# A change to a kernel

A Trainium2 kernel in Tile. Each change is traced through the code before it is run; then its result is given, and at the end why.

## The inputs

From the reference program:

~~~python
D_MODEL = 2048
BATCH = 1
SEQ = 256
DEPTH = 1
N_META = 16
CHUNK = 64
MIX_WIDTH = D_MODEL
GLA_WIDTH = MIX_WIDTH // 2
POOL_WIDTH = MIX_WIDTH - GLA_WIDTH
GLA_HEADS = 4
GLA_DV = GLA_WIDTH // GLA_HEADS
GLA_DK = GLA_DV // 2
GLA_KW = GLA_HEADS * GLA_DK
GATE_RANK = 16
GATE_TAU = 16.0
POOL_WINDOWS = (2, 4, 8, 16)
POOL_GROUPS = len(POOL_WINDOWS)
POOL_GC = POOL_WIDTH // POOL_GROUPS
D_FF = 4 * D_MODEL
EPS = 1e-6
SPLIT_POINTS = (
    GLA_KW,
    2 * GLA_KW,
    2 * GLA_KW + GLA_WIDTH,
    2 * GLA_KW + 2 * GLA_WIDTH,
    2 * GLA_KW + 2 * GLA_WIDTH + GATE_RANK,
)
D_IN = 2 * GLA_KW + 2 * GLA_WIDTH + GATE_RANK + POOL_WIDTH
kernel_name = "hybrid_gla_multiscale_pool_meta"
_drawn_inputs = setup_inputs
def setup_inputs(seed: int = 0) -> dict:
    key = jax.random.key(seed)
    ks = jax.random.split(key, 16)
    f32 = jnp.float32
    nrm = lambda k, shape, s: jax.random.normal(k, shape, f32) * s
    return {
        "x": nrm(ks[0], (BATCH, SEQ, D_MODEL), 1.0),
        "meta_tokens": nrm(ks[1], (N_META, D_MODEL), 1.0),
        "norm1_w": 1.0 + nrm(ks[2], (DEPTH, D_MODEL), 0.02),
        "w_in": nrm(ks[3], (DEPTH, D_MODEL, D_IN), D_MODEL ** -0.5),
        "gate_w2": nrm(ks[4], (DEPTH, GATE_RANK, GLA_KW), GATE_RANK ** -0.5),
        "gate_b": nrm(ks[5], (DEPTH, GLA_KW), 0.1),
        "gla_norm_w": 1.0 + nrm(ks[6], (DEPTH, GLA_DV), 0.02),
        "pool_w": nrm(ks[7], (DEPTH, POOL_GROUPS, POOL_GC, POOL_GC), POOL_GC ** -0.5),
        "pool_scale": 1.0 + nrm(ks[8], (DEPTH, POOL_WIDTH), 0.1),
        "w_out": nrm(ks[9], (DEPTH, MIX_WIDTH, D_MODEL), MIX_WIDTH ** -0.5),
        "norm2_w": 1.0 + nrm(ks[10], (DEPTH, D_MODEL), 0.02),
        "mlp_w1": nrm(ks[11], (DEPTH, D_MODEL, D_FF), D_MODEL ** -0.5),
        "mlp_w2": nrm(ks[12], (DEPTH, D_FF, D_MODEL), D_FF ** -0.5),
        "final_norm_w": 1.0 + nrm(ks[13], (D_MODEL,), 0.02),
    }
def setup_inputs(seed=0):
    import zlib
    import numpy as np
    out = dict(_drawn_inputs(seed))
    spreads = {}
    factors = {'norm1_w': 3.012,
     'gate_b': 3.486,
     'gla_norm_w': 20.308,
     'norm2_w': 10.806,
     'final_norm_w': 21.343,
     'pool_scale': 3.202}
    for name, (base, spread) in spreads.items():
        noise = np.random.default_rng([zlib.crc32(name.encode()), seed]).standard_normal(out[name].shape)
        drawn = base * np.exp(spread * noise) if base else spread * noise
        out[name] = __import__('jax').numpy.asarray(drawn.astype(out[name].dtype))
    for name, factor in factors.items():
        out[name] = (out[name] * factor).astype(out[name].dtype)
    return out
~~~

## The kernel

This version passes the check below.

~~~python
from contextlib import ExitStack
import concourse.bass as bass
import concourse.tile as tile
from concourse import mybir
from concourse._compat import with_exitstack
F32 = mybir.dt.float32
F32R = mybir.dt.float32r
I32 = mybir.dt.int32
AF = mybir.ActivationFunctionType
ALU = mybir.AluOpType
PSUM = bass.MemoryType.PSUM
P = 128
D = 2048
KD = D // P
S = 256
NT = S // P
META = 16
L = META + S
H = 4
DK = 128
DV = 256
RANK = 16
FF = 4 * D
GROUPS = 8
EPS = 1e-6
MAGIC = 0x5F3759DF
C_TRI, C_AFH, C_AFT, C_AFM, C_ID, C_ONE, C_MASK = 0, 128, 192, 320, 416, 544, 672
N_TRI, N_CONST = 416, 800
REP = 6
@with_exitstack
def hybrid_gla_pool_kernel(
    ctx: ExitStack,
    tc: tile.TileContext,
    wts: bass.AP,
    xT: bass.AP,
    x: bass.AP,
    meta: bass.AP,
    w_glr: bass.AP,
    gate_w2: bass.AP,
    rows: bass.AP,
    cols: bass.AP,
    pool_w: bass.AP,
    const: bass.AP,
    out: bass.AP,
):
    nc = tc.nc
    act, dve, pe = nc.scalar, nc.vector, nc.tensor
    cp = ctx.enter_context(tc.tile_pool(name="cp", bufs=1))
    mp = ctx.enter_context(tc.tile_pool(name="mp", bufs=4))
    rawp = ctx.enter_context(tc.tile_pool(name="rawp", bufs=4))
    hip = ctx.enter_context(tc.tile_pool(name="hip", bufs=4))
    lop = ctx.enter_context(tc.tile_pool(name="lop", bufs=4))
    banks = ctx.enter_context(ExitStack())
    accp = banks.enter_context(tc.tile_pool(name="accp", bufs=4, space=PSUM))
    gpp = banks.enter_context(tc.tile_pool(name="gpp", bufs=4, space=PSUM))
    gstack = ctx.enter_context(ExitStack())
    big = gstack.enter_context(tc.tile_pool(name="big", bufs=1))
    gt = gstack.enter_context(tc.tile_pool(name="gt", bufs=4))
    gq = gstack.enter_context(tc.tile_pool(name="gq", bufs=1))
    def acc():
        return accp.tile([P, 512], F32, tag="acc", name="acc")
    def gp():
        return gpp.tile([P, 512], F32, tag="gp", name="gp")
    def split(raw, hi, lo):
        act.copy(out=hi, in_=raw)
        last_lo[:] = [dve.tensor_tensor(out=lo, in0=raw, in1=hi.bitcast(F32), op=ALU.subtract)]
    last_lo = []
    side = []
    def idle():
        pass
    riders = []
    def run_side():
        while side:
            f = side.pop(0)
            f()
            if f not in riders:
                break
    def raw_chunk(ci, parts=1):
        raw = rawp.tile([P, 2048], F32, tag="raw", name="raw")
        n = 2048 // parts
        for i in range(parts):
            nc.sync.dma_start(out=raw[:, i * n : (i + 1) * n], in_=wts[ci, :, i * n : (i + 1) * n])
        return raw
    def halves(raw):
        res = []
        for hf in range(2):
            hi = hip.tile([P, 1024], F32R, tag="hi", name="hi")
            lo = lop.tile([P, 1024], F32R, tag="lo", name="lo")
            split(raw[:, hf * 1024 : (hf + 1) * 1024], hi, lo)
            res.append((hi, lo))
        return res
    cst = cp.tile([P, N_CONST], F32, name="cst")
    ident = cst[:, C_ID : C_ID + P]
    col = cp.tile([P, 24], F32, name="col")
    n2, psc = col[:, 0:16], col[:, 16:24]
    one = cp.tile([P, 1], F32, name="one")
    dve.memset(one, 1.0)
    warm = cp.tile([P, 512], mybir.dt.bfloat16, name="warm")
    dve.memset(warm, 1.0)
    ps = gp()
    for _ in range(9):
        pe.matmul(ps, warm[:, :P], warm, start=True, stop=True)
    u_hi = big.tile([P, KD, L], F32R, tag="u_hi", name="u_hi")
    u_lo = big.tile([P, KD, L], F32R, tag="u_lo", name="u_lo")
    def load_x(k0, n, eng=nc.sync):
        st = mp.tile([P, 4, L + 1], F32, tag="m", name="xTs")
        eng.dma_start(out=st[:, :n], in_=xT[:, k0 : k0 + n, :])
        return st
    x_first = [load_x(k, 1, act) for k in range(2)]
    warm = cp.tile([P, 1], F32, name="warm1")
    act.activation(warm, one, AF.Exp)
    def make_u(k, st):
        w = st[:, L : L + 1]
        act.activation(u_hi[:, k, :], st[:, :L], AF.Copy, scale=w)
        dve.scalar_tensor_tensor(
            out=u_lo[:, k, :], in0=st[:, :L], scalar=w,
            in1=u_hi[:, k, :].bitcast(F32), op0=ALU.mult, op1=ALU.subtract,
        )
    early = gq.tile([P, 768], F32, tag="gw0", name="early")
    glr_raw, gb = early[:, 512:], early[:, :512]
    g2 = gq.tile([96, 512], F32, tag="gw1", name="g2")
    g2r = gq.tile([96, 512], F32R, name="g2r")
    gnw = gq.tile([P, DV], F32, name="gnw")
    def rsqrt(dst, ssq, n, parts, w):
        v = cp.tile([P, w], F32, tag="rs_v", name="rs_v", bufs=2)[:parts]
        a = cp.tile([P, w], F32, tag="rs_a", name="rs_a", bufs=2)[:parts]
        dve.tensor_scalar(out=v, in0=ssq, scalar1=1.0 / n, scalar2=EPS, op0=ALU.mult, op1=ALU.add)
        dve.tensor_scalar(
            out=dst.bitcast(I32), in0=v.bitcast(I32), scalar1=-0.5, scalar2=float(MAGIC),
            op0=ALU.mult, op1=ALU.add,
        )
        for _ in range(3):
            dve.tensor_tensor(out=a, in0=v, in1=dst, op=ALU.mult)
            dve.scalar_tensor_tensor(out=a, in0=a, scalar=-0.5, in1=dst, op0=ALU.mult, op1=ALU.mult)
            dve.scalar_tensor_tensor(out=dst, in0=a, scalar=1.5, in1=dst, op0=ALU.add, op1=ALU.mult)
    ssq1 = cp.tile([P, 3], F32, name="ssq1")
    dve.memset(ssq1, 1.0)
    rstd = cp.tile([P, 3], F32, name="rstd")
    rbc = cp.tile([P, L], F32, name="rbc")
    xn = {}
    def rms1_load(t):
        xn[t] = mp.tile([P, D], F32, tag="m", name="xn")
        nc.sync.dma_start(out=xn[t] if t < 2 else xn[t][:META], in_=x[:, t, :] if t < 2 else meta)
    def rms1_sum(t):
        v = xn[t] if t < 2 else xn[t][:META]
        act.activation(v, v, AF.Square, accum_out=ssq1[: P if t < 2 else META, t : t + 1])
    def rms1_end():
        rsqrt(rstd, ssq1, D, P, 3)
    def rms1_rows():
        ps = gp()
        for t in range(3):
            n = P if t < 2 else META
            o = META + t * P if t < 2 else 0
            dg = gt.tile([P, P], F32, tag="sm", name="dg")
            dve.tensor_scalar(
                out=dg[:n, :n], in0=ident[:n, :n], scalar1=rstd[:n, t : t + 1], scalar2=None, op0=ALU.mult
            )
            pe.matmul(ps[:, o : o + n], cst[:n, C_ONE : C_ONE + P], dg[:n, :n], start=True, stop=True)
        dve.tensor_copy(out=rbc, in_=ps[:, :L])
    def ws_strip(raws, lo_t, side=None):
        n = L - lo_t
        ps = [acc(), acc()]
        for c, raw in enumerate(raws):
            if callable(raw):
                raw = raw()
            for hf, (hi, lo) in enumerate(halves(raw)):
                for j in range(4):
                    k = c * 8 + hf * 4 + j
                    for m in range(2):
                        o = ps[m][:, :n]
                        cs = slice(j * 256 + m * P, j * 256 + (m + 1) * P)
                        pe.matmul(o, hi[:, cs], u_hi[:, k, lo_t:L], start=k == 0, stop=False)
                        pe.matmul(o, hi[:, cs], u_lo[:, k, lo_t:L], start=False, stop=False)
                        pe.matmul(o, lo[:, cs], u_hi[:, k, lo_t:L], start=False, stop=k == KD - 1)
                run_side()
        return [p[:, :n] for p in ps]
    def as_chunk(ps, ci, a_hi, a_lo, off, ks, k0, first, last):
        hs = halves(raw_chunk(ci))
        for j in range(4):
            hi, lo = hs[j // 2]
            cs = slice((j % 2) * 512, (j % 2 + 1) * 512)
            k = k0 + j
            for t in range(NT):
                ts = slice(off + t * P, off + (t + 1) * P)
                st, sp = first and j == 0, last and j == 3
                pe.matmul(ps[t], a_hi[:, k, ts], hi[:, cs], start=st, stop=False)
                pe.matmul(ps[t], a_hi[:, k, ts], lo[:, cs], start=False, stop=False)
                pe.matmul(ps[t], a_lo[:, k, ts], hi[:, cs], start=False, stop=sp)
            if j % 2:
                run_side()
    kp = [acc() for _ in range(H)]
    for c in range(4):
        raw = rawp.tile([P, 2048], F32, tag="raw", name="raw")
        xs = {}
        if c == 0:
            steps = ((0, 1), (1, 1), (2, 2))
        else:
            steps = ((0, 4),)
        for o, n in steps:
            st = x_first[o] if c == 0 and o < 2 else load_x(4 * c + o, n)
            for j in range(n):
                xs[o + j] = st[:, j]
            nc.sync.dma_start(
                out=raw[:, o * 512 : (o + n) * 512], in_=wts[c, :, o * 512 : (o + n) * 512]
            )
        w = []
        for hf in range(2):
            hi = hip.tile([P, 1024], F32R, tag="hi", name="hi")
            lo = lop.tile([P, 1024], F32R, tag="lo", name="lo")
            for j in (2 * hf, 2 * hf + 1):
                make_u(4 * c + j, xs[j])
                cs = slice((j % 2) * 512, (j % 2 + 1) * 512)
                split(raw[:, j * 512 : (j + 1) * 512], hi[:, cs], lo[:, cs])
            w.append((hi, lo))
        for jj in ((0,), (1,), (2, 3)) if c == 0 else ((0, 1), (2, 3)) if c < 3 else ((0, 1, 2, 3),):
            for m in range(H):
                for j in jj:
                    k = 4 * c + j
                    hi, lo = w[j // 2]
                    o = kp[m][:, :L]
                    cs = slice((j % 2) * 512 + m * P, (j % 2) * 512 + (m + 1) * P)
                    pe.matmul(o, hi[:, cs], u_hi[:, k, :], start=k == 0, stop=False)
                    pe.matmul(o, hi[:, cs], u_lo[:, k, :], start=False, stop=False)
                    pe.matmul(o, lo[:, cs], u_hi[:, k, :], start=False, stop=k == KD - 1)
    ci = 4
    nc.sync.dma_start(out=glr_raw, in_=w_glr)
    nc.sync.dma_start(out=cst, in_=const)
    nc.sync.dma_start(out=col, in_=cols)
    nc.sync.dma_start(out=g2, in_=gate_w2)
    nc.sync.dma_start(out=gb, in_=rows[:, 0:512].partition_broadcast(P))
    nc.sync.dma_start(out=gnw, in_=rows[:, 512:768].partition_broadcast(P))
    kT = [gq.tile([P, L], F32, name=f"kT{h}") for h in range(H)]
    for m in range(H):
        if m % 2:
            dve.tensor_copy(out=kT[m], in_=kp[m][:, :L])
        else:
            act.copy(out=kT[m], in_=kp[m][:, :L])
    def norm_k():
        for m in range(H):
            dve.tensor_tensor(out=kT[m], in0=kT[m], in1=rbc, op=ALU.mult)
            dve.tensor_tensor(out=kT[m][:, :META], in0=kT[m][:, :META], in1=rbc[:, :META], op=ALU.mult)
    def norm_k_late():
        rms1_rows()
        norm_k()
    cr = gq.tile([P, N_TRI], F32R, name="cr")
    act.copy(out=cr, in_=cst[:, :N_TRI])
    for t in range(3):
        side.append(lambda t=t: rms1_sum(t))
    side += [idle, rms1_end, idle, idle, norm_k_late]
    def first_loads():
        for t in range(3):
            rms1_load(t)
    side[:0] = [idle, idle, first_loads]
    def ws_next(lo_t=0):
        nonlocal ci
        a, b = ci, ci + 1
        ci += 2
        return ws_strip([lambda: raw_chunk(a), lambda: raw_chunk(b)], lo_t)
    gl = gq.tile([P, KD, 96], F32R, tag="vn2", name="gl")
    glr_v = glr_raw.rearrange("p (k c) -> p k c", c=RANK)
    for r in range(0, 96, 32):
        act.copy(out=gl[:, :, r : r + 16], in_=glr_v)
        dve.tensor_tensor(
            out=gl[:, :, r + 16 : r + 32], in0=glr_v, in1=gl[:, :, r : r + 16].bitcast(F32), op=ALU.subtract
        )
    act.copy(out=g2r, in_=g2)
    dve.tensor_tensor(out=g2r[32:64], in0=g2[32:64], in1=g2r[32:64].bitcast(F32), op=ALU.subtract)
    ps = acc()
    for k in range(KD):
        pe.matmul(ps[:96, :L], gl[:, k, :], u_hi[:, k, :], start=k == 0, stop=False)
        pe.matmul(ps[:96, :L], gl[:, k, :], u_lo[:, k, :], start=False, stop=k == KD - 1)
    glrT = gq.tile([96, L], F32R, name="glrT")
    act.copy(out=glrT, in_=ps[:96, :L])
    dve.tensor_tensor(out=glrT[64:96], in0=ps[64:96, :L], in1=glrT[64:96].bitcast(F32), op=ALU.subtract)
    lgs = []
    def log_gates():
        g, lg, l_hi, l_lo = (mp.tile([P, 3, 512], d, tag="m", name="lg") for d in (F32, F32, F32R, F32R))
        lgs.extend((l_hi, l_lo, g, lg))
        dve.memset(g[:, 2], 0.0)
        for t in (2, 0, 1):
            n = P if t < 2 else META
            o = META + t * P if t < 2 else 0
            ps = gp()
            pe.matmul(ps[:n], glrT[:, o : o + n], g2r, start=True, stop=True)
            dve.scalar_tensor_tensor(
                out=g[:n, t], in0=ps[:n], scalar=rstd[:n, t : t + 1], in1=gb[:n], op0=ALU.mult, op1=ALU.add
            )
        act.activation(lg, g, AF.Abs)
        act.activation(lg, lg, AF.Exp, scale=-1.0)
        act.activation(lg, lg, AF.Ln, bias=1.0)
    def log_gates_end():
        l_hi, l_lo, g, lg = lgs
        dve.scalar_tensor_tensor(out=lg, in0=g, scalar=0.0, in1=lg, op0=ALU.min, op1=ALU.subtract)
        split(lg, l_hi, l_lo)
    eG = [gq.tile([P, S], F32, name=f"eG{h}") for h in range(H)]
    kk = [gq.tile([P, 2, 3, 64], F32, name=f"kk{h}") for h in range(H)]
    RM = REP * META
    ke = [gq.tile([P, RM + P], F32, name=f"ke{h}") for h in range(H)]
    dtot = gq.tile([P, H], F32, name="dtot")
    def gates(h, t):
        hs = slice(h * DK, (h + 1) * DK)
        ps = gp()
        if t < 2:
            n = 320 if t == 0 else 192
            r = cr[:, C_TRI : C_TRI + n]
            for i in range(2):
                pe.matmul(ps[:, :n], lgs[i][:, t, hs], r, start=i == 0, stop=i == 1)
            ts = slice(t * P, (t + 1) * P)
            act.activation(eG[h][:, ts], ps[:, 0:128], AF.Exp)
            act.activation(
                kk[h][:, t, 0::2], ps[:, 0:128].rearrange("p (c b) -> p c b", c=2), AF.Exp, scale=-1.0
            )
            act.activation(kk[h][:, t, 1], ps[:, 128:192], AF.Exp)
            if t == 0:
                act.activation(ke[h][:, RM:], ps[:, 192:320], AF.Exp)
        else:
            r = cr[:META, C_AFM : C_AFM + RM]
            for i in range(2):
                pe.matmul(ps[:, :RM], lgs[i][:META, 2, hs], r, start=i == 0, stop=i == 1)
            act.activation(ke[h][:, :RM], ps[:, :RM], AF.Exp)
            kv = kT[h][:, META:].rearrange("p (t c b) -> p t c b", t=2, c=2)
            km = ke[h][:, :RM].rearrange("p (r c) -> p r c", c=META)
            kr = kT[h][:, :META].unsqueeze(1).to_broadcast([P, REP, META])
            dve.tensor_tensor(out=km, in0=kr, in1=km, op=ALU.mult)
            dve.tensor_tensor(out=ke[h][:, RM:], in0=kT[h][:, META : META + P], in1=ke[h][:, RM:], op=ALU.mult)
            for c, k0 in ((0, 0), (1, 0), (2, 1)):
                dve.tensor_tensor(out=kk[h][:, :, c], in0=kv[:, :, k0], in1=kk[h][:, :, c], op=ALU.mult)
            dve.tensor_tensor(
                out=dtot[:, h : h + 1], in0=eG[h][:, 63:64], in1=eG[h][:, 127:128], op=ALU.mult
            )
    side += [log_gates, idle, idle, log_gates_end, idle]
    for h in range(H):
        for t in range(2):
            side.append(lambda h=h, t=t: [gates(h, i) for i in ((0,), (1, 2))[t]])
    vn = [gq.tile([P, H * DV], F32, tag=f"vn{t}", name=f"vn{t}") for t in range(2)]
    vm = gq.tile([RM, H * DV], F32R, tag="vn2", name="vm")
    def values(i, p):
        vT = gt.tile([P, 512 + 2 * RM], F32, tag="tmp", name="vT")
        for m in range(2):
            dve.tensor_copy(out=vT[:, m * S : (m + 1) * S], in_=p[m][:, META:])
            o = 512 + m * RM
            dve.tensor_copy(
                out=vT[:, o : o + RM].rearrange("p (r c) -> p r c", c=META),
                in_=p[m][:, :META].unsqueeze(1).to_broadcast([P, REP, META]),
            )
        def back():
            vs = slice(i * 256, (i + 1) * 256)
            for t in range(2):
                ps = gp()
                for m in range(2):
                    o = m * S + t * P
                    pe.transpose(ps[:, m * P : (m + 1) * P], vT[:, o : o + P], ident)
                act.activation(vn[t][:, vs], ps[:, :256], AF.Copy, scale=rstd[:, t : t + 1])
            ps = gp()
            for m in range(2):
                o = 512 + m * RM
                pe.transpose(ps[:RM, m * P : (m + 1) * P], vT[:, o : o + RM], ident)
            act.activation(vm[:, vs], ps[:RM, :256], AF.Copy, scale=0.5)
            dve.scalar_tensor_tensor(
                out=vm[32:64, vs], in0=ps[32:64, :256], scalar=0.5,
                in1=vm[32:64, vs].bitcast(F32), op0=ALU.mult, op1=ALU.subtract,
            )
        riders.append(back)
        side.insert(side.index(norm_k_late) + 1 if norm_k_late in side else 0, back)
    for i in range(4):
        values(i, ws_next())
    qd = [gq.tile([P, S], F32, name=f"qd{h}") for h in range(H)]
    qi = [gq.tile([P, 3 * P], F32, name=f"qi{h}") for h in range(H)]
    far_sc = mp.tile([P, H, S], F32R, tag="m", name="far_sc")
    sm = [far_sc[:RM, h, :S] for h in range(H)]
    sx = [kT[h][:, META : META + P] for h in range(H)]
    sc = [gq.tile([P, S], F32, name=f"sc{h}") for h in range(H)]
    gw = [gq.tile([P, H * DV], F32, tag=f"gw{t}", name=f"gw{t}") for t in range(2)]
    ssqo = cp.tile([P, 2 * H], F32, name="ssqo")
    rso = cp.tile([P, 2 * H], F32, name="rso")
    def evac_q(h, p):
        dve.tensor_tensor(out=qd[h], in0=p, in1=rbc[:, META:], op=ALU.mult)
        dve.scalar_tensor_tensor(
            out=qd[h], in0=qd[h], scalar=float(DK) ** -0.5, in1=eG[h], op0=ALU.mult, op1=ALU.mult
        )
        qv = qd[h].rearrange("p (t c) -> p t c", t=2)
        iv = qi[h].rearrange("p (t c) -> p t c", t=3)[:, 0::2]
        act.copy(out=iv[:, :, :64], in_=qv[:, :, :64])
        for t in range(2):
            dve.tensor_scalar(
                out=iv[:, t, 64:], in0=qv[:, t, 64:], scalar1=eG[h][:, t * P + 63 : t * P + 64],
                scalar2=None, op0=ALU.mult,
            )
        dve.tensor_scalar(
            out=qi[h][:, P : 2 * P], in0=qi[h][:, 2 * P :], scalar1=dtot[:, h : h + 1], scalar2=None, op0=ALU.mult
        )
    def far(h):
        ps = gp()
        pe.matmul(ps[:RM, :S], ke[h][:, :RM], qi[h][:, :S], start=True, stop=True)
        pe.matmul(ps[:, S : S + P], ke[h][:, RM:], qi[h][:, 2 * P :], start=True, stop=True)
        act.copy(out=sm[h], in_=ps[:RM, :S])
        dve.tensor_tensor(
            out=sm[h][64:], in0=ps[64:RM, :S], in1=sm[h][64:].bitcast(F32), op=ALU.subtract
        )
        act.copy(out=sx[h], in_=ps[:, S : S + P])
    def scores(h):
        ps = gp()
        dve.memset(sc[h], 0.0)
        kf = kk[h].rearrange("p t c b -> p t (c b)")
        for t in range(2):
            for c in range(2):
                cs = slice(t * P + c * 64, t * P + (c + 1) * 64)
                pe.matmul(ps[:, cs], kf[:, t, 64 * c : 64 * c + P], qd[h][:, cs], start=True, stop=True)
        for t in range(2):
            ts = slice(t * P, (t + 1) * P)
            dve.copy_predicated(
                out=sc[h][:, ts], mask=cst[:, C_MASK : C_MASK + P].bitcast(I32), data=ps[:, ts]
            )
    def output(h, t):
        vs = slice(h * DV, (h + 1) * DV)
        ts = slice(t * P, (t + 1) * P)
        ps = gp()
        pe.matmul(ps[:, :DV], sm[h][:, ts], vm[:, vs], start=True, stop=False)
        if t:
            pe.matmul(ps[:, :DV], sx[h], vn[0][:, vs], start=False, stop=False)
        pe.matmul(ps[:, :DV], sc[h][:, ts], vn[t][:, vs], start=False, stop=True)
        i = t * H + h
        junk = gt.tile([P, 544], F32, tag="tmp", name="junk")[:, :DV]
        act.activation(junk, ps[:, :DV], AF.Square, accum_out=ssqo[:, i : i + 1])
        dve.tensor_tensor(out=gw[t][:, vs], in0=ps[:, :DV], in1=gw[t][:, vs], op=ALU.mult)
    def evac_r(s, ps):
        for t in range(2):
            g = gw[t][:, s * 512 : (s + 1) * 512]
            act.activation(g, ps[t], AF.Silu, scale=rstd[:, t : t + 1])
            for h in range(2):
                dve.tensor_tensor(
                    out=g[:, h * DV : (h + 1) * DV], in0=g[:, h * DV : (h + 1) * DV], in1=gnw, op=ALU.mult
                )
    for i in range(2):
        p = ws_next(META)
        for m in range(2):
            evac_q(2 * i + m, p[m])
            side.append(lambda h=2 * i + m: far(h))
            side.append(lambda h=2 * i + m: scores(h))
    def evac_hl(hi, lo, ps):
        act.copy(out=hi, in_=ps)
        dve.tensor_tensor(out=lo, in0=ps, in1=hi.bitcast(F32), op=ALU.subtract)
    for s in range(2):
        rp = [acc(), acc()]
        for c in range(4):
            as_chunk(rp, ci, u_hi, u_lo, META, 4, 4 * c, c == 0, c == 3)
            ci += 1
        evac_r(s, rp)
        for h in (2 * s, 2 * s + 1):
            for t in range(2):
                side.append(lambda h=h, t=t: output(h, t))
    mg = []
    def gla_norm(t):
        rsqrt(rso[:, t * H : (t + 1) * H], ssqo[:, t * H : (t + 1) * H], DV, P, H)
        for h in range(H):
            vs = slice(h * DV, (h + 1) * DV)
            dve.tensor_scalar(
                out=gw[t][:, vs], in0=gw[t][:, vs], scalar1=rso[:, t * H + h : t * H + h + 1],
                scalar2=None, op0=ALU.mult,
            )
    def gla_T(t, b):
        if not mg:
            mg.append(mp.tile([P, 8, S], F32R, tag="m", name="mg_hi"))
            mg.append(mp.tile([P, 8, S], F32R, tag="m", name="mg_lo"))
        ps = gp()
        for j in range(4):
            k = b * 4 + j
            pe.transpose(ps[:, j * P : (j + 1) * P], gw[t][:, k * P : (k + 1) * P], ident)
        pv = ps.rearrange("p (j c) -> p j c", c=P)
        ts = slice(t * P, (t + 1) * P)
        evac_hl(mg[0][:, 4 * b : 4 * b + 4, ts], mg[1][:, 4 * b : 4 * b + 4, ts], pv)
    for t in range(2):
        side.append(lambda t=t: gla_norm(t))
        for b in range(2):
            side.append(lambda t=t, b=b: gla_T(t, b))
    mo = []
    def pooling(g, p):
        pu = gt.tile([P, 2, L], F32, tag="tmp", name="pu")
        t0 = META - (2 << g)
        for m in range(2):
            dve.tensor_tensor(out=pu[:, m, t0:], in0=p[m], in1=rbc[:, t0:], op=ALU.mult)
        pw = gt.tile([P, 2, 256], F32, tag="pw", name="pw", bufs=2)
        nc.sync.dma_start(out=pw, in_=pool_w[:, g])
        def windows():
            cur, lo = pu, t0
            for i in range(g + 1):
                w = 1 << i
                nxt = gt.tile([P, 2, L], F32, tag="tmp", name="win")
                lo += w
                dve.tensor_tensor(
                    out=nxt[:, :, lo:], in0=cur[:, :, lo:], in1=cur[:, :, lo - w : L - w], op=ALU.add
                )
                cur = nxt
            y = gt.tile([P, 2, L], F32, tag="tmp", name="y")[:, :, META:]
            dve.scalar_tensor_tensor(
                out=y, in0=cur[:, :, META:], scalar=1.0 / (2 << g), in1=pu[:, :, META:],
                op0=ALU.mult, op1=ALU.subtract,
            )
            wh = gt.tile([P, 4, 256], F32R, tag="wh", name="wh", bufs=1)
            wl = gt.tile([P, 4, 256], F32R, tag="wl", name="wl", bufs=1)
            split(pw, wh[:, :2], wl[:, :2])
            split(y, wh[:, 2:], wl[:, 2:])
            ops.extend((wh, wl))
        ops = []
        def rest():
            wh, wl = ops
            if not mo:
                mo.append(mp.tile([P, 8, S], F32R, tag="m", name="mo_hi"))
                mo.append(mp.tile([P, 8, S], F32R, tag="m", name="mo_lo"))
            for m in range(2):
                ps = gp()
                for k in range(2):
                    ms = slice(m * P, (m + 1) * P)
                    pe.matmul(ps[:, :S], wh[:, k, ms], wh[:, 2 + k], start=k == 0, stop=False)
                    pe.matmul(ps[:, :S], wh[:, k, ms], wl[:, 2 + k], start=False, stop=False)
                    pe.matmul(ps[:, :S], wl[:, k, ms], wh[:, 2 + k], start=False, stop=k == 1)
                c = 2 * g + m
                act.activation(mo[0][:, c], ps[:, :S], AF.Copy, scale=psc[:, c : c + 1])
                dve.scalar_tensor_tensor(
                    out=mo[1][:, c], in0=ps[:, :S], scalar=psc[:, c : c + 1],
                    in1=mo[0][:, c].bitcast(F32), op0=ALU.mult, op1=ALU.subtract,
                )
        return [windows, idle, rest]
    for g in range(4):
        p = ws_next(META - (2 << g))
        if g == 3:
            while side:
                side.pop(0)()
            gstack.close()
            xy = ctx.enter_context(tc.tile_pool(name="xy", bufs=4))
            lp = ctx.enter_context(tc.tile_pool(name="lp", bufs=1))
            zt = ctx.enter_context(tc.tile_pool(name="zt", bufs=2))
            as1 = ctx.enter_context(tc.tile_pool(name="as1", bufs=1))
            gt = gstack.enter_context(tc.tile_pool(name="gt2", bufs=4))
        side[1:1] = pooling(g, p)
    h = lp.tile([P, NT, D], F32, name="h")
    for t in range(NT):
        nc.sync.dma_start(out=h[:, t, :], in_=x[:, t, :])
    ssq2 = cp.tile([P, NT, 4], F32, name="ssq2")
    rs2 = cp.tile([P, NT], F32, name="rs2")
    tot = cp.tile([P, NT], F32, name="tot")
    ssq3 = cp.tile([P, NT, 5], F32, name="ssq3")
    rs3 = cp.tile([P, NT], F32, name="rs3")
    u2 = [[xy.tile([P, 8, S], F32R, tag="xy", name="u2") for _ in range(2)] for _ in range(2)]
    ur = [gt.tile([P, 8, S], F32, tag=f"ur{i}", name=f"ur{i}", bufs=1) for i in range(2)]
    def add_h(p, t, a, b, ssq=None):
        hs = h[:, t, a:b]
        dve.tensor_tensor(out=hs, in0=p, in1=hs, op=ALU.add)
        if ssq is not None:
            junk = zt.tile([P, 512], F32, tag="r", name="junk2")[:, : b - a]
            act.activation(junk, hs, AF.Square, accum_out=ssq)
    def turn4(src):
        ps = gp()
        for j in range(4):
            pe.transpose(ps[:, j * P : (j + 1) * P], src[:, j * P : (j + 1) * P], ident)
        return ps
    def make_u2(s, t):
        pv = turn4(h[:, t, s * 512 : (s + 1) * 512]).rearrange("p (j c) -> p j c", c=P)
        ks, ts = slice(4 * s % 8, 4 * s % 8 + 4), slice(t * P, (t + 1) * P)
        raw, u_h, u_l = (u[:, ks, ts] for u in (ur[s // 2], *u2[s // 2]))
        w = n2[:, 4 * s : 4 * s + 4].unsqueeze(2).to_broadcast([P, 4, P])
        dve.tensor_tensor(out=raw, in0=pv, in1=w, op=ALU.mult)
        act.copy(out=u_h, in_=raw)
        dve.tensor_tensor(out=u_l, in0=raw, in1=u_h.bitcast(F32), op=ALU.subtract)
    wo = {}
    for src, s in (("g", 0), ("g", 1), ("o", 0), ("o", 1), ("g", 2), ("o", 2), ("g", 3), ("o", 3)):
        if src == "g":
            wo[s] = [acc(), acc()]
        a = mg if src == "g" else mo
        for c in range(2):
            as_chunk(wo[s], ci, a[0], a[1], 0, 4, 4 * c, src == "g" and c == 0, src == "o" and c == 1)
            ci += 1
        if src == "o":
            for t in range(NT):
                add_h(wo[s][t], t, s * 512, (s + 1) * 512, ssq2[:, t, s : s + 1])
            for t in range(NT):
                side.append(lambda s=s, t=t: make_u2(s, t))
    for t in range(NT):
        dve.tensor_reduce(out=tot[:, t : t + 1], in_=ssq2[:, t, :], axis=mybir.AxisListType.X, op=ALU.add)
    rsqrt(rs2, tot, D, P, NT)
    rs2q = cp.tile([P, NT], F32, name="rs2q")
    dve.tensor_tensor(out=rs2q, in0=rs2, in1=rs2, op=ALU.mult)
    rb2 = cp.tile([P, S], F32, name="rb2")
    def rms2_rows():
        ps = gp()
        for t in range(NT):
            dg = zt.tile([P, P], F32, tag="q", name="dg2")
            dve.tensor_scalar(out=dg, in0=ident, scalar1=rs2[:, t : t + 1], scalar2=None, op0=ALU.mult)
            pe.matmul(ps[:, t * P : (t + 1) * P], cst[:, C_ONE : C_ONE + P], dg, start=True, stop=True)
        dve.tensor_copy(out=rb2, in_=ps[:, :S])
    full = [mp.tile([P, 8, S], F32, tag="m", name="a") for _ in range(2)]
    ops_a, asp = {}, [as1]
    def blk(t, kh):
        return full[kh][:, :, t * P : (t + 1) * P]
    def norm_a(t, kh):
        ts = slice(t * P, (t + 1) * P)
        r = rb2[:, ts].unsqueeze(1).to_broadcast([P, 8, P])
        dve.tensor_tensor(out=blk(t, kh), in0=ur[kh][:, :, ts], in1=r, op=ALU.mult)
    def operand(i, t, kh, sign=1.0):
        a = blk(t, kh)
        hi, lo = (asp[-1].tile([P, 8, P], F32R, name=f"{n}{i}") for n in ("ah", "al"))
        if sign > 0:
            act.copy(out=hi, in_=a)
            dve.tensor_tensor(out=lo, in0=a, in1=hi.bitcast(F32), op=ALU.subtract)
        else:
            act.activation(hi, a, AF.Copy, scale=-1.0)
            dve.scalar_tensor_tensor(
                out=lo, in0=a, scalar=-1.0, in1=hi.bitcast(F32), op0=ALU.mult, op1=ALU.subtract
            )
        ops_a[i] = (hi, lo)
    def combine(dst, x0, x1, op):
        dve.tensor_tensor(out=blk(*dst), in0=blk(*x0), in1=blk(*x1), op=op)
    def prepare():
        def n11():
            norm_a(0, 0)
            operand(1, 0, 0)
        def n22():
            norm_a(1, 1)
            operand(4, 1, 1)
        def n21():
            norm_a(1, 0)
            norm_a(0, 1)
            gstack.close()
            asp.append(ctx.enter_context(tc.tile_pool(name="as2", bufs=1)))
        def s5():
            combine((1, 1), (1, 1), (1, 0), ALU.subtract)
            operand(5, 1, 1)
        def s67():
            combine((1, 0), (0, 0), (1, 0), ALU.subtract)
            combine((0, 0), (0, 0), (1, 1), ALU.add)
        def s3():
            operand(2, 0, 1)
            combine((0, 1), (0, 0), (0, 1), ALU.subtract)
        return [
            rms2_rows, n11, n22, n21, s5, s67, s3, lambda: operand(3, 0, 1),
            lambda: operand(6, 0, 0, -1.0), lambda: operand(7, 1, 0),
        ]
    rz = {}
    def z_pair():
        return [mp.tile([P, 8, S], F32R, tag="m", name=n) for n in ("z_hi", "z_lo")]
    def z_back(g, s, t, q):
        def back():
            z_hi, z_lo = rz[g]
            pv = turn4(q).rearrange("p (j c) -> p j c", c=P)
            ts = slice(t * P, (t + 1) * P)
            evac_hl(z_hi[:, 4 * s : 4 * s + 4, ts], z_lo[:, 4 * s : 4 * s + 4, ts], pv)
        return back
    side += prepare()
    rz[0] = z_pair()
    for s in range(2):
        ps = [acc(), acc()]
        for c in range(4):
            as_chunk(ps, ci, u2[c // 2][0], u2[c // 2][1], 0, 4, 4 * (c % 2), c == 0, c == 3)
            ci += 1
        for t in range(NT):
            r = zt.tile([P, 512], F32, tag="r", name="r")
            act.activation(r, ps[t], AF.Relu, scale=rs2q[:, t : t + 1])
            q = zt.tile([P, 512], F32, tag="q", name="q")
            dve.scalar_tensor_tensor(out=q, in0=ps[t], scalar=0.0, in1=r, op0=ALU.max, op1=ALU.mult)
            side.insert(t, z_back(0, s, t, q))
    while len(side) > 2:
        side.pop(0)()
    banks.close()
    accp = ctx.enter_context(tc.tile_pool(name="pair", bufs=3, space=PSUM))
    gpp = ctx.enter_context(tc.tile_pool(name="turn", bufs=2, space=PSUM))
    sump = ctx.enter_context(tc.tile_pool(name="sum", bufs=1, space=PSUM))
    def xy_load(c):
        raw = xy.tile([P, 2048], F32, tag="xy", name="blk")
        nc.sync.dma_start(out=raw, in_=wts[c])
        return raw
    def product(i, ps, raws, start):
        a_hi, a_lo = ops_a[i]
        for c in range(2):
            for hf, (hi, lo) in enumerate(halves(raws[c])):
                for j in range(2):
                    k = c * 4 + hf * 2 + j
                    cs = slice(j * 512, (j + 1) * 512)
                    kw = dict(skip_group_check=True)
                    pe.matmul(ps, a_hi[:, k], hi[:, cs], start=start and k == 0, stop=False, **kw)
                    pe.matmul(ps, a_hi[:, k], lo[:, cs], start=False, stop=False, **kw)
                    pe.matmul(ps, a_lo[:, k], hi[:, cs], start=False, stop=k == 7, **kw)
            run_side()
    def add_raw(dst, src):
        dve.tensor_tensor(out=dst, in0=dst, in1=src, op=ALU.add)
    def keep(ps, name):
        x = zt.tile([P, 512], F32, tag=name, name=name, bufs=1)
        act.copy(out=x, in_=ps)
        return x
    def hidden(g, s, t, ps, x, sign):
        q = zt.tile([P, 512], F32, tag="q", name="q")
        if x is None:
            r = ps
        else:
            r = zt.tile([P, 512], F32, tag="r", name="r")
            dve.tensor_tensor(out=r, in0=ps, in1=x, op=ALU.add)
        act.activation(q, r, AF.Relu, scale=sign)
        act.activation(q, q, AF.Square)
        side.append(z_back(g, s, t, q))
    def group(g):
        nonlocal ci
        base = ci
        ci += 16
        rz[g] = z_pair()
        z_hi, z_lo = rz[g - 1]
        pair = []
        def half(j):
            if j % 2 == 0:
                pair[:] = [acc(), acc()]
            as_chunk(pair, base + 8 + j, z_hi, z_lo, 0, 4, 4 * (j % 2), j % 2 == 0, j % 2 == 1)
            if j % 2:
                for t in range(NT):
                    add_h(pair[t], t, j // 2 * 512, (j // 2 + 1) * 512)
        b_a, b_d, b_b = (sump.tile([P, 512], F32, tag=n, name=n) for n in ("sa", "sd", "sb"))
        xs = [xy_load(base), xy_load(base + 1)]
        zs = [xy_load(base + 2), xy_load(base + 3)]
        product(1, b_a, xs, True)
        x1 = keep(b_a, "x1")
        add_raw(xs[0], zs[0])
        half(0)
        if g == 1:
            half(1)
        ys = [raw_chunk(base + 4), raw_chunk(base + 5)]
        add_raw(xs[1], zs[1])
        product(5, b_d, xs, True)
        x5 = keep(b_d, "x5")
        add_raw(xs[0], ys[0])
        if g > 1:
            half(1)
            add_raw(xs[1], ys[1])
            product(3, b_d, ys, False)
            half(2)
            add_raw(zs[0], ys[0])
            half(3)
            add_raw(zs[1], ys[1])
            product(6, b_a, xs, False)
        else:
            half(2)
            product(3, b_d, ys, False)
            with tc.issue_after(last_lo[0].ins):
                add_raw(xs[1], ys[1])
            half(3)
            with tc.issue_after(last_lo[0].ins):
                add_raw(zs[0], ys[0])
            product(6, b_a, xs, False)
        x2 = keep(b_a, "x2")
        hidden(g, 1, 0, b_d, x2, -1.0)
        vs = [raw_chunk(base + 6), raw_chunk(base + 7)]
        if g > 1:
            add_raw(xs[0], vs[0])
            half(4)
            add_raw(xs[1], vs[1])
            product(7, b_a, zs, False)
        else:
            half(4)
            with tc.issue_after(last_lo[0].ins):
                add_raw(zs[1], ys[1])
            product(7, b_a, zs, False)
            with tc.issue_after(last_lo[0].ins):
                add_raw(xs[0], vs[0])
        hidden(g, 1, 1, b_a, x5, -1.0)
        half(5)
        if g == 1:
            with tc.issue_after(last_lo[0].ins):
                add_raw(xs[1], vs[1])
        product(4, b_a, xs, False)
        hidden(g, 0, 1, b_a, None, 1.0)
        half(6)
        product(2, b_b, vs, True)
        hidden(g, 0, 0, b_b, x1, 1.0)
        half(7)
        del rz[g - 1]
    for g in range(1, GROUPS):
        group(g)
    while side:
        side.pop(0)()
    z_hi, z_lo = rz.pop(GROUPS - 1)
    e = [[xy.tile([P, 2048], F32R, tag="xy", name="e") for _ in range(2)] for _ in range(2)]
    fw = mp.tile([P, D], F32, tag="m", name="fw")
    nc.sync.dma_start(out=fw, in_=rows[:, 768 : 768 + D].partition_broadcast(P))
    dve.tensor_scalar(out=fw, in0=fw, scalar1=-1.0 / 8192.0, scalar2=None, op0=ALU.mult)
    def finish(t, w, ps, n):
        v, a, y, part = (cp.tile([P, 1], F32, name=f"fin{i}{t}") for i in range(4))
        dve.tensor_reduce(out=part, in_=ssq3[:, t, :n], axis=mybir.AxisListType.X, op=ALU.add)
        dve.tensor_scalar(out=part, in0=part, scalar1=D * EPS, scalar2=None, op0=ALU.add)
        hs = h[:, t, D - w :]
        dve.tensor_tensor(out=hs, in0=ps[:, :w], in1=hs, op=ALU.add)
        junk = zt.tile([P, 512], F32, tag="q", name="junk3")[:, :w]
        dve.scalar_tensor_tensor(
            out=junk, in0=hs, scalar=1.0, in1=hs, op0=ALU.mult, op1=ALU.mult, accum_out=ssq3[:, t, n : n + 1]
        )
        dve.tensor_scalar(
            out=v, in0=ssq3[:, t, n : n + 1], scalar1=part, scalar2=1.0 / D, op0=ALU.add, op1=ALU.mult
        )
        dve.tensor_scalar(
            out=y.bitcast(I32), in0=v.bitcast(I32), scalar1=-0.5, scalar2=float(MAGIC), op0=ALU.mult, op1=ALU.add
        )
        f = 3.0
        for i in range(3):
            dve.scalar_tensor_tensor(out=a, in0=y, scalar=v, in1=y, op0=ALU.mult, op1=ALU.mult)
            o = y if i < 2 else rs3[:, t : t + 1]
            dve.scalar_tensor_tensor(out=o, in0=a, scalar=-f, in1=y, op0=ALU.add, op1=ALU.mult)
            f = 12.0 if i == 0 else 768.0
        r, a0 = rs3[:, t : t + 1], D - 512
        o = out[t * P : (t + 1) * P]
        dve.scalar_tensor_tensor(out=hs, in0=hs, scalar=r, in1=fw[:, D - w :], op0=ALU.mult, op1=ALU.mult)
        if w < 512:
            act.activation(h[:, t, a0 : D - w], h[:, t, a0 : D - w], AF.Copy, scale=r)
        nc.sync.dma_start(out=o[:, a0:], in_=h[:, t, a0:])
        act.activation(h[:, t, 1024:a0], h[:, t, 1024:a0], AF.Copy, scale=r)
        act.dma_start(out=o[:, 1024:a0], in_=h[:, t, 1024:a0])
        dve.tensor_scalar(out=h[:, t, :1024], in0=h[:, t, :1024], scalar1=r, scalar2=None, op0=ALU.mult)
        nc.sync.dma_start(out=o[:, :1024], in_=h[:, t, :1024])
    tail = []
    for s in range(4):
        ws = []
        for c in range(2):
            raw = raw_chunk(ci)
            ci += 1
            if s == 2:
                for hf in range(2):
                    hi, lo = (p[:, hf * 1024 : (hf + 1) * 1024] for p in e[c])
                    split(raw[:, hf * 1024 : (hf + 1) * 1024], hi, lo)
                    ws.append((hi, lo))
            else:
                ws += halves(raw)
        tail.append(ws)
        todo = ((0, (s,)), (1, (s,))) if s < 2 else () if s == 2 else ((0, (2, 3)), (1, (2, 3)))
        for t, strips in todo:
            for q in strips:
                parts = 2 if (t, q) == (1, 3) else 1
                w = 512 // parts
                for i in range(parts):
                    ps = acc()
                    for k in range(8):
                        hi, lo = tail[q][k // 2]
                        cs = slice((k % 2) * 512 + i * w, (k % 2) * 512 + (i + 1) * w)
                        ts = slice(t * P, (t + 1) * P)
                        pe.matmul(ps[:, :w], z_hi[:, k, ts], hi[:, cs], start=k == 0, stop=False)
                        pe.matmul(ps[:, :w], z_hi[:, k, ts], lo[:, cs], start=False, stop=False)
                        pe.matmul(ps[:, :w], z_lo[:, k, ts], hi[:, cs], start=False, stop=k == 7)
                    a = q * 512 + i * w
                    if a + w == D:
                        finish(t, w, ps, 3 + t)
                        continue
                    add_h(ps[:, :w], t, a, a + w, ssq3[:, t, q + i : q + i + 1])
                    dve.tensor_tensor(
                        out=h[:, t, a : a + w], in0=h[:, t, a : a + w], in1=fw[:, a : a + w], op=ALU.mult
                    )
def _weights(np, w_in, w_out, w1, w2):
    def ws(a):
        n = a.shape[1] // 256
        b = a.reshape(2, 8, P, n, 256).transpose(3, 0, 2, 1, 4)
        return b.reshape(n * 2, P, 2048)
    def st(a):
        c, n = a.shape[0] // 512, a.shape[1] // 512
        b = a.reshape(c, 4, P, n, 512).transpose(3, 0, 2, 1, 4)
        return b.reshape(n, c, P, 2048)
    parts = [st(w_in[:, 512:1024]).reshape(-1, P, 2048), ws(w_in[:, 1024:2048]), ws(w_in[:, 0:512])]
    parts.append(st(w_in[:, 2048:3072]).reshape(-1, P, 2048))
    parts.append(ws(w_in[:, 3088:4112]))
    o = st(w_out)
    for s, half in ((0, 0), (1, 0), (0, 1), (1, 1), (2, 0), (2, 1), (3, 0), (3, 1)):
        parts.append(o[s, 2 * half : 2 * half + 2])
    a, b = st(w1), st(w2)
    def m1(g):
        parts.append(a[2 * g : 2 * g + 2].reshape(-1, P, 2048))
    def m2(g):
        parts.append(b[:, 2 * g : 2 * g + 2].reshape(-1, P, 2048))
    m1(0)
    for g in range(1, GROUPS):
        for kh, n in ((0, 0), (0, 1), (1, 1), (1, 0)):
            parts.append(a[2 * g + n, 2 * kh : 2 * kh + 2])
        m2(g - 1)
    m2(GROUPS - 1)
    return np.concatenate(parts, axis=0)
def _constants(np):
    c = np.zeros((P, N_CONST), np.float32)
    i = np.arange(P)
    same = (i[:, None] // 64) == (i[None, :] // 64)
    upto = same & (i[:, None] <= i[None, :])
    c[:, C_ID : C_ID + P] = np.eye(P)
    c[:, C_TRI : C_TRI + P] = upto / 16.0
    c[:, C_AFH : C_AFH + 64] = (same & (i[:, None] > i[None, :]))[:, :64] / 16.0
    c[:, C_AFT : C_AFT + P] = (i[:, None] > i[None, :]) / 16.0
    c[:, C_ONE : C_ONE + P] = 1.0
    c[:, C_MASK : C_MASK + P] = i[:, None] <= i[None, :]
    j = np.arange(META)
    c[:META, C_AFM : C_AFM + REP * META] = np.tile((j[:, None] > j[None, :]) / 16.0, (1, REP))
    return c
def kernel(**inputs):
    import numpy as np
    import concourse.bacc as bacc
    from concourse.bass_utils import run_bass_kernel_spmd
    f = {n: np.asarray(a) for n, a in inputs.items()}
    x, meta = f["x"][0], f["meta_tokens"]
    w_in = f["w_in"][0]
    seq = np.concatenate([meta, x], axis=0)
    g2 = np.tile(f["gate_w2"][0], (6, 1))
    arrays = {
        "wts": _weights(np, w_in, f["w_out"][0], f["mlp_w1"][0], f["mlp_w2"][0]),
        "xT": np.concatenate([seq, f["norm1_w"]], axis=0).T.reshape(KD, P, L + 1).transpose(1, 0, 2),
        "x": x.reshape(NT, P, D).transpose(1, 0, 2),
        "meta": meta,
        "w_glr": w_in[:, 3072:3088].reshape(KD, P, RANK).transpose(1, 0, 2).reshape(P, KD * RANK),
        "gate_w2": g2,
        "rows": np.concatenate([f["gate_b"][0], f["gla_norm_w"][0], f["final_norm_w"]])[None, :],
        "cols": np.concatenate(
            [f["norm2_w"][0].reshape(KD, P).T,
             f["pool_scale"][0].reshape(8, P).T], axis=1),
        "pool_w": f["pool_w"][0].reshape(4, 2, P, 256).transpose(2, 0, 1, 3),
        "const": _constants(np),
    }
    arrays = {f"in_{n}": np.ascontiguousarray(a) for n, a in arrays.items()}
    nc = bacc.Bacc("TRN2", target_bir_lowering=False, num_devices=1, dynamic_dma_scratch_size=2048)
    args = [
        nc.dram_tensor(n, a.shape, mybir.dt.from_np(a.dtype), kind="ExternalInput").ap()
        for n, a in arrays.items()
    ]
    args.append(nc.dram_tensor("out_0", (S, D), F32, kind="ExternalOutput").ap())
    with tile.TileContext(nc) as tc:
        hybrid_gla_pool_kernel(tc, *args)
    r = run_bass_kernel_spmd(nc, [arrays], core_ids=[0])
    return np.asarray(r.results[0]["out_0"]).reshape(1, S, D)
~~~

## The check

Each version is built for the chip and then run in the instruction-level simulator with its race detector on. The run must end, and the outputs must be finite and agree with the reference within bounds. A version can fail by a data race, a semaphore race, a deadlock, NaN or inf, wrong values, a read of memory that it has not written, or a refusal by the build. The simulator fills memory that was never written with NaN and refuses most reads of bytes that still belong to an earlier tile. Tile gives a tile its slot at its first write; tiles of one tag take their slots in the order in which the code first writes them, while other ready work may be reordered; a deadlock over slots is found when the kernel is built.

## Change 1, to the kernel above

~~~diff
--- before.py
+++ after.py
@@ -63,8 +63,8 @@
         return gpp.tile([P, 512], F32, tag="gp", name="gp")
     def split(raw, hi, lo):
         act.copy(out=hi, in_=raw)
-        last_lo[:] = [dve.tensor_tensor(out=lo, in0=raw, in1=hi.bitcast(F32), op=ALU.subtract)]
-    last_lo = []
+        lows.append(dve.tensor_tensor(out=lo, in0=raw, in1=hi.bitcast(F32), op=ALU.subtract))
+    lows = []
     side = []
     def idle():
         pass
@@ -290,8 +290,9 @@
         act.activation(lg, lg, AF.Ln, bias=1.0)
     def log_gates_end():
         l_hi, l_lo, g, lg = lgs
-        dve.scalar_tensor_tensor(out=lg, in0=g, scalar=0.0, in1=lg, op0=ALU.min, op1=ALU.subtract)
-        split(lg, l_hi, l_lo)
+        with tc.issue_after(lows[-1].ins):
+            dve.scalar_tensor_tensor(out=lg, in0=g, scalar=0.0, in1=lg, op0=ALU.min, op1=ALU.subtract)
+            split(lg, l_hi, l_lo)
     eG = [gq.tile([P, S], F32, name=f"eG{h}") for h in range(H)]
     kk = [gq.tile([P, 2, 3, 64], F32, name=f"kk{h}") for h in range(H)]
     RM = REP * META
@@ -328,7 +329,7 @@
             dve.tensor_tensor(
                 out=dtot[:, h : h + 1], in0=eG[h][:, 63:64], in1=eG[h][:, 127:128], op=ALU.mult
             )
-    side += [log_gates, idle, idle, log_gates_end, idle]
+    side += [log_gates, idle, idle, idle, log_gates_end, idle]
     for h in range(H):
         for t in range(2):
             side.append(lambda h=h, t=t: [gates(h, i) for i in ((0,), (1, 2))[t]])
@@ -736,10 +737,10 @@
         else:
             half(2)
             product(3, b_d, ys, False)
-            with tc.issue_after(last_lo[0].ins):
+            with tc.issue_after(lows[-1].ins):
                 add_raw(xs[1], ys[1])
             half(3)
-            with tc.issue_after(last_lo[0].ins):
+            with tc.issue_after(lows[-1].ins):
                 add_raw(zs[0], ys[0])
             product(6, b_a, xs, False)
         x2 = keep(b_a, "x2")
@@ -752,15 +753,15 @@
             product(7, b_a, zs, False)
         else:
             half(4)
-            with tc.issue_after(last_lo[0].ins):
+            with tc.issue_after(lows[-1].ins):
                 add_raw(zs[1], ys[1])
             product(7, b_a, zs, False)
-            with tc.issue_after(last_lo[0].ins):
+            with tc.issue_after(lows[-1].ins):
                 add_raw(xs[0], vs[0])
         hidden(g, 1, 1, b_a, x5, -1.0)
         half(5)
         if g == 1:
-            with tc.issue_after(last_lo[0].ins):
+            with tc.issue_after(lows[-1].ins):
                 add_raw(xs[1], vs[1])
         product(4, b_a, xs, False)
         hidden(g, 0, 1, b_a, None, 1.0)
~~~

### Trace

1. The diff, in order.
   - `split`: the DVE subtract is now appended to the list `lows`, where `last_lo[:]` held only the latest one. Same operands and buffers.
   - `log_gates_end`: its DVE instructions now sit inside `tc.issue_after(lows[-1].ins)`. Tiles `lg`, `l_hi`, `l_lo` (tag "m").
   - `side += [...]`: a third `idle` stands before `log_gates_end`. This moves the pop positions of `log_gates_end`, all `gates` entries and whatever follows. Tiles involved: `eG`, `kk`, `ke`, `dtot`.
   - `group`: five uses of `last_lo[0].ins` become `lows[-1].ins`.

2. `lows` against `last_lo`. The old list was replaced at each call, so index 0 was the latest subtract. The new list grows, and `lows[-1]` is the latest. The functions look the name up when called, and `lows = []` runs before the first `split`. All five sites in `group` name the same instruction as before. No remaining use of `last_lo` is printed. This place closes.

3. `issue_after` in `log_gates_end`. Can it form a cycle? The argument is evaluated at block entry, so `lows[-1]` is a subtract already traced in `halves` of the current strip, on DVE. The edge goes from an earlier DVE instruction to later ones. That subtract depends on a raw chunk load, on an act copy and on its `lo` slot (4 bufs), whose older readers are matmuls already traced. None of them needs `l_hi`, `l_lo` or `lg`. The act copy inside `split` is on another engine and receives no edge. No cycle appears here.

4. Initial queue. Three `rms1_sum` entries are appended, then `[idle, rms1_end, idle, idle, norm_k_late]`, and `[idle, idle, first_loads]` is placed in front: 11 entries. `log_gates`, three idles, `log_gates_end` and one idle follow, then eight gates entries, written g(h,t). Entry g(h,0) runs `gates(h, 0)`; entry g(h,1) runs `gates(h, 1)` and `gates(h, 2)`. The kp phase makes no `run_side` call.

5. Pops per strip. `ws_strip` has two raws with two halves each and calls `run_side()` once per half, so 4 calls. `run_side` pops until it meets a function that is not in `riders`; an `idle` ends a call.
   - Strip 0, calls 1 to 4: idle, idle, first_loads, sum0. Then `values(0)` inserts back0 after `norm_k_late`.
   - Strip 1, calls 5 to 8: sum1, sum2, idle, rms1_end. back1 is inserted after `norm_k_late`, before back0.
   - Strip 2, calls 9 to 12: idle, idle, norm_k_late, then back1, back0 and log_gates in one call. back2 goes to the front.
   - Strip 3, calls 13 to 16: back2 with idle, idle, idle, log_gates_end. back3 goes to the front.
   `rstd` is written at call 8, before its readers at call 12, so that order holds.

6. First q strip, `p = ws_next(META)` with i = 0, calls 17 to 20:
   - 17: back3, then the trailing idle.
   - 18: g(0,0).
   - 19: g(0,1).
   - 20: g(1,0).
   The direct calls `evac_q(0, p[0])` and `evac_q(1, p[1])` follow. They do not go through the queue.
   With the old list the pops were 15 log_gates_end, 16 idle, 17 back3 with g(0,0), 18 g(0,1), 19 g(1,0), 20 g(1,1). The old placement therefore fitted with no call to spare.

7. Who has written what `evac_q(0)` reads? `eG[0]` columns 0:128 come from call 18 and columns 128:256 from call 19. `dtot[:, 0:1]` comes from `gates(0, 2)` in call 19. `rbc` comes from call 11. All are in place.

8. And for `evac_q(1)`? It reads `in1=eG[h]` over all 256 columns, `scalar1=eG[h][:, t * P + 63 : t * P + 64]` for t = 0 and 1, and `scalar1=dtot[:, h : h + 1]`. The writer of `eG[1][:, 128:256]` is `act.activation(eG[h][:, ts], ps[:, 0:128], AF.Exp)` with t = 1, inside g(1,1). The writer of `dtot[:, 1:2]` is the last line of `gates(1, 2)`, also inside g(1,1). That entry is still at the head of `side` and pops at call 21, in the next strip. So the code traces the reads before any write of those bytes.

9. Can scheduling or dependency tracking rescue it? Dependencies follow the traced order: the later write becomes a write-after-read on the early read, so it is held behind that read. The tiles have slots already, `eG[1]` through g(1,0) and `dtot` through h = 0, so the fault does not depend on slot assignment. `gq` is opened at the start with bufs=1, and these tiles have names of their own. No memset and no earlier tile fills their bytes. The 128 columns of `eG[1]` and column 1 of `dtot` are therefore never-written memory on every schedule.

10. Second q strip, i = 1, calls 21 to 24: g(1,1), g(2,0), g(2,1), g(3,0). `evac_q(3)` then reads `eG[3][:, 128:]` and `dtot[:, 3:4]` before g(3,1). It is the same fault, met later. The far and scores entries are appended behind the gates entries, so their own `ke` and `kk` reads come after those writes.

11. The rest of the shift. `log_gates_end` at call 16 still precedes g(0,0) at call 18. Tag "m" tiles keep their first-write order: `far_sc` is first written in `far`, after the gates reads of `l_hi` and `l_lo`. No size or bank changes.

12. Weighing. The renamed list and the ordering edge are harmless. The added `idle` pushes g(1,1) past the direct call `evac_q(1)`, which is certain on every schedule. The first symptom expected is the DVE multiply in `evac_q(1)` reading the unwritten half of `eG[1]`. The NaN fill would also carry into `qd[1]` and the output, but the read of never-written memory comes first. The forecast is a failure by a read of unwritten memory.

Verdict before the run: it reads memory that it has not written, or goes out of bounds (chance of passing: 3 in 100).

### Result

The version read memory that it had not written, or went out of bounds.

~~~text
RuntimeError: Attempt to read data for sbuf tensor eG1_473 (id: 54) accessed memory that's partially uninitialized
~~~

## Trying a fix

Steps 6 to 8 found this: tensor `eG1_473` is `eG[1]`, partially uninitialized because `gates(1, 1)` waits for call 21, after `evac_q(1)` is traced. Dropping the trailing `idle` restores all four deadlines, `eG[3]` and `dtot` included, and keeps the later `log_gates_end`.

~~~diff
--- before.py
+++ after.py
@@ -330,5 +330,5 @@
                 out=dtot[:, h : h + 1], in0=eG[h][:, 63:64], in1=eG[h][:, 127:128], op=ALU.mult
             )
-    side += [log_gates, idle, idle, idle, log_gates_end, idle]
+    side += [log_gates, idle, idle, idle, log_gates_end]
     for h in range(H):
         for t in range(2):
~~~

Call 16 still runs `log_gates_end`; call 17 runs back3 and g(0,0), and calls 18 to 20 run g(0,1), g(1,0) and g(1,1). The second q strip then finishes g(3,1) at call 24, before `evac_q(3)`. Tile sizes and tag order stay the same. The remaining risk is the `issue_after` edge, but it starts at an already traced subtract whose inputs and slot need nothing from the log gates, so a pass is expected. Chance of passing: 94 in 100.

The patched version passed the check.

The pass confirms that g(1,1) and g(3,1) are traced before `evac_q(1)` and `evac_q(3)`; it does not show which read raised the message, and the patched version was not run on a chip. The patch cures the fault and keeps `lows`, the ordering block and the later `log_gates_end`. It gives up the idle call between `log_gates_end` and g(0,0). Call 20 still leaves no spare call, and the code shows no other place to mend.

## Why change 1 failed

The rule comes from the code's queue and the check: the tile bytes that a DVE operand reads need a writer traced before the read. Before the change, the two idles between `log_gates` and `log_gates_end` and the one behind it brought the second entry of head 1 to the last call of the first q strip, which protected the direct call that follows.

A chip would be harmed: the read takes leftover bytes as gate factors, since the write comes later on every schedule. Not run.

The trace in hindsight. Steps 5, 6 and 8 decided it, by counting one non-rider pop per `run_side` and setting the direct call `evac_q(1)` against the entry still queued. The message confirms the half-written `eG[1]`. It does not test the same fault at `evac_q(3)` (step 10) or the `dtot` columns. The patched version is free of both: its call 20 runs the second entry of head 1 before `evac_q(1)`, and its calls 21 to 24 run both entries of head 2 and both of head 3 before `evac_q(2)` and `evac_q(3)`. Step 5 is wrong to place the readers of `rstd` at call 12 only: `norm_k_late` reads it first, through `rms1_rows`, at call 11. That is still after the write at call 8, so the verdict does not change. Its pass also bears out steps 2 and 3, since it keeps `lows` and the `issue_after` block.

To carry over. When an entry is added to a deferred-work queue popped a fixed number of times, recount the pops up to each direct call that reads what a queued entry writes, here each `evac_q`.
